# A change to a kernel

A Trainium2 kernel in raw Bass. Each change is traced through the code before it is run; then its result is given, and at the end why.

## The inputs

From the reference program:

~~~python
D_MODEL = 1024
BATCH = 1
SEQ = 256
DEPTH = 2
DEC_BATCH = 8
DEC_SEQ = 8
PAST_LEN = 2048
PAGE_SIZE = 128
BRANCH_W = D_MODEL
N_BRANCH = 3
D_FF = ((8 * D_MODEL // 3 + 127) // 128) * 128
CHUNK = 128
EPS = 1e-6
RET_HEADS = 8
RET_DK = BRANCH_W // RET_HEADS
RET_DV = BRANCH_W // RET_HEADS
RET_GN_EPS = 1e-5
ROPE_BASE = 10000.0
SSM_HEADDIM = 64
SSM_HEADS = BRANCH_W // SSM_HEADDIM
SSM_GROUPS = 2
SSM_STATE = 128
CONV_W = 4
CONV_DIM = BRANCH_W + 2 * SSM_GROUPS * SSM_STATE
RWKV_HEADDIM = 64
RWKV_HEADS = BRANCH_W // RWKV_HEADDIM
LORA_W = 64
LORA_A = 64
LORA_G = 128
RWKV_PROJ = 3 * BRANCH_W + LORA_W + LORA_A + LORA_G
RWKV_GN_EPS = 64e-5
N_MEM = 256
X_HEADS = 4
X_HEAD_DIM = D_MODEL // X_HEADS
RET_PROJ = 4 * BRANCH_W
SSM_PROJ = BRANCH_W + CONV_DIM + SSM_HEADS
GATE_PROJ = N_BRANCH * D_MODEL
PROJ = RET_PROJ + SSM_PROJ + RWKV_PROJ + GATE_PROJ
PROJ_SPLITS = [RET_PROJ, RET_PROJ + SSM_PROJ, RET_PROJ + SSM_PROJ + RWKV_PROJ]
~~~

The reference program's inputs, by name, type and shape:

~~~text
x_prompt: float32 [1, 256, 1024]
x_sample: float32 [8, 8, 1024]
mem_prompt: float32 [1, 256, 1024]
state_ret: float32 [2, 8, 8, 128, 128]
state_ssm: float32 [2, 8, 16, 64, 128]
state_conv: float32 [2, 8, 3, 1536]
state_rwkv: float32 [2, 8, 16, 64, 64]
state_shift: float32 [2, 8, 1, 3328]
cache_mem_k: float32 [2, 8, 256, 4, 256]
cache_mem_v: float32 [2, 8, 256, 4, 256]
ffa_norm: float32 [2, 1024]
ffa_w1: float32 [2, 1024, 2816]
ffa_w3: float32 [2, 1024, 2816]
ffa_w2: float32 [2, 2816, 1024]
mix_norm: float32 [2, 1024]
w_in: float32 [2, 1024, 13072]
ssm_conv_w: float32 [2, 4, 1536]
ssm_conv_b: float32 [2, 1536]
ssm_dt_bias: float32 [2, 16]
ssm_a_log: float32 [2, 16]
ssm_d: float32 [2, 16]
ssm_norm: float32 [2, 1024]
rwkv_mu: float32 [2, 3328]
rwkv_w0: float32 [2, 1024]
rwkv_w_w2: float32 [2, 64, 1024]
rwkv_a0: float32 [2, 1024]
rwkv_w_a2: float32 [2, 64, 1024]
rwkv_w_g2: float32 [2, 128, 1024]
rwkv_k_k: float32 [2, 1024]
rwkv_k_a: float32 [2, 1024]
rwkv_r_k: float32 [2, 16, 64]
rwkv_lnx_g: float32 [2, 1024]
rwkv_lnx_b: float32 [2, 1024]
w_branch: float32 [2, 3, 1024, 1024]
w_out: float32 [2, 1024, 1024]
xattn_norm: float32 [2, 1024]
mem_norm: float32 [2, 1024]
xattn_wq: float32 [2, 1024, 1024]
xattn_wk: float32 [2, 1024, 1024]
xattn_wv: float32 [2, 1024, 1024]
xattn_wo: float32 [2, 1024, 1024]
ffb_norm: float32 [2, 1024]
ffb_w1: float32 [2, 1024, 2816]
ffb_w3: float32 [2, 1024, 2816]
ffb_w2: float32 [2, 2816, 1024]
final_norm: float32 [1024]
~~~

## The kernel

This version passes the check below. Parts that the changes do not touch are left out, as marked.

~~~python
from contextlib import ExitStack, nullcontext
import math
import numpy as np
import concourse.bass as bass
from concourse import mybir
from concourse.alu_op_type import AluOpType as ALU
F32, F32R = mybir.dt.float32, mybir.dt.float32r
ACT = mybir.ActivationFunctionType
AX_X = mybir.AxisListType.X
P = 128
D = 1024
KT = D // P
L = 2
TP = 256
NS, SL = 8, 8
# ... lines 16 to 22 left out
NX = 4
CB = 12
RT = 26
C64 = 64
NCH = TP // C64
LEVELS = 5
# ... lines 29 to 32 left out
PF = {}
# ... lines 34 to 51 left out
AHEAD = 2
# ... lines 53 to 60 left out
RANK = {_p: _i for _i, _p in enumerate(SPLIT)}
# ... lines 62 to 67 left out
def constants():
# ... lines 69 to 74 left out
    pos = np.concatenate([np.arange(TP), np.tile(PAST + np.arange(SL), NS)]).astype(np.float32)
    fr = np.float32(10000.0) ** (-np.arange(64, dtype=np.float32) / np.float32(64))
    ang = (pos[None, :] * fr[:, None].astype(np.float32)).astype(np.float32)
    c["cos"] = np.tile(np.cos(ang), (2, 1))
    c["sin"] = np.concatenate([np.sin(ang), -np.sin(ang)])
    c["eps"] = np.tile([[EPS, RET_EPS, RWKV_EPS, 10 * np.log(2)]], (P, 1))
# ... lines 81 to 95 stand in the diff
    c["seqcol"] = two(np.arange(64)[:, None] // SL == np.arange(NS)[None, :])
    seqrow = (np.arange(NS)[:, None] == np.arange(64)[None, :] // SL)
# ... lines 98 to 104 stand in the diff
    c["reset64"] = np.tile(r, (P, 1))
    r = np.ones(T)
    r[:TP:P] = 0
    r[TP::SL] = 0
# ... lines 109 to 133 left out
class Marks:
    def __init__(self, sem, names):
        self.sem = sem
        self.value = {n: i + 1 for i, n in enumerate(names)}
        self.hits = 0
        assert len(self.value) == len(names)
    def hit(self, name):
        self.hits += 1
        assert self.value[name] == self.hits, (name, self.value[name], self.hits)
        return self.hits
class Engine:
    def __init__(self, eng, own):
        self.eng, self.own, self.n = eng, own, 0
    def __call__(self, ins):
        self.n += 1
        ins.then_inc(self.own, 1)
        self.eng.wait_ge(self.own, self.n)
    def mark(self, ins, marks, name):
        value = marks.hit(name)
        ins.then_inc(marks.sem, 1)
        self.eng.wait_ge(marks.sem, value)
    def wait(self, marks, name):
        self.eng.wait_ge(marks.sem, marks.value[name])
    def restart(self):
        self.eng.sem_clear(self.own)
        self.n = 0
NORMS = ["ffa", "mix", "mem", "xattn", "ffb"]
SUMS = ["mix", "mem", "xattn", "ffb"]
PAIRS = {"ffa": "ffa13", "mix": "rwkv", "ret": "ret_out", "ssd": "ssd_out", "rwkv": "rwkv_out", "out": "out",
         "mem": "memk", "xattn": "xq", "xo": "xo", "ffb": "ffb13"}
PARTS = range(4)
# ... lines 165 to 170 stand in the diff
def two_ahead(first, then, n):
    return [(first, 0), (first, 1)] + [s for b in range(n) for s in ((then, b), (first, b + 2)) if s[1] < n]
def levels_of(c):
    return list(range(1, (SLEVELS if c == NCH else LEVELS) + 1))
def rwkv_steps(engine):
    out = []
    for c in range(NCH + 1):
# ... lines 178 to 202 stand in the diff
    if engine == "P":
        out += [("update", p) for p in range(KT)]
    return out
def ssd_steps(engine):
    out = {"P": ["tok"], "V": ["x", "u", "dt", "small", "tok", (0, "cumd")], "A": ["e", "ln", "exps", "negated"]}[engine]
# ... lines 208 to 228 left out
def ret_steps(engine):
# ... lines 230 to 233 left out
    steps = [(tb, q) for tb in range(3) for q in range(2)]
# ... lines 235 to 243 left out
UNITS = [("p", t, hd) for t in range(2) for hd in range(NX)] + [("s", b, 0) for b in SAMPLES]
def att_steps(engine):
    n, four = len(UNITS), 2 * NX + 3
# ... lines 247 to 263 left out
def build(nc, ins, outs):
    with ExitStack() as ctx:
# ... lines 266 to 277 left out
        omu = ctx.enter_context(nc.sbuf_tensor("omu", [P, RT], F32))
# ... lines 279 to 281 left out
        pendt = ctx.enter_context(nc.sbuf_tensor("chunk_decay", [P, KT * (NCH + NS)], F32))
        gp = ctx.enter_context(nc.psum_tensor("gemm_banks", [P, RING, 512], F32))
        mp = ctx.enter_context(nc.psum_tensor("mixer_banks", [P, 4, 512], F32))
        def bank(k):
            return mp[:, k, :] if k < 4 else gp[:, k - 4, :]
# ... lines 287 to 291 left out
        class Region:
            def __init__(self, at=0, end=AW):
                self.at, self.end = at, end
            def __call__(self, *dims):
                n = math.prod(dims)
                assert self.at + n <= self.end, (self.at, n, self.end)
                v = arena[:, self.at:self.at + n]
                self.at += n
                return split(v, *dims)
        def split(v, *dims):
            if len(dims) < 2:
                return v
            names = "abcdef"[:len(dims)]
            return v.rearrange(f"p ({' '.join(names)}) -> p {' '.join(names)}", **dict(zip(names, dims)))
        def K(name, lo=0, hi=P):
            a, n = CONST[name]
            return const[lo:hi, a:a + n]
        def PR(name, i=0, parts=P):
            a, _ = PF[name]
# ... lines 311 to 313 left out
        def rep(v, n):
            return v.unsqueeze(1).to_broadcast([v.shape[0], n, v.shape[1]])
        def head_rows(hh):
            return slice(64 * hh, 64 * hh + 64)
        def each(v, n):
            return v.unsqueeze(len(v.shape)).to_broadcast([*v.shape, n])
# ... lines 320 to 324 left out
        R = Region(0, X0)
# ... lines 326 to 332 left out
        R = Region(0, X0)
        merged = R(KT, T)
        gtmp = R(2, T)
        R = Region(2 * KT * T, X0)
# ... lines 337 to 342 left out
        R = Region(0, 6 * KT * T)
# ... lines 344 to 348 left out
        R = Region(6 * KT * T + KT * NMEM, X0)
# ... lines 350 to 356 left out
        R = Region()
        mixed = R(RT, T)
        S = split(flat(mixed)[:, 24 * T:24 * T + KT * C64], KT, C64)
        AR = R(KT, NCH + 1, 2, C64)
        assert R.at >= FF_END
        Bt = R(KT, T)
        bd = R(3, KT, 2 * C64)
        assert R.at + FT * T <= X0
        act_high = nc.alloc_sbuf_tensor_at("act_high", [P, FT, T], F32R, offset=arena_at + 4 * R.at)
        Btokbd, Ktokbd = bd[:, 0], bd[:, 2]
        lora_w = split(arena[:, RT * T:RT * T + 2 * D], 2, D)
        gain = split(arena[:, RT * T + 2 * D:RT * T + 2 * D + KT * T], KT, T)
# ... lines 369 to 377 stand in the diff
        pend, pends = split(pendt[:, 0:KT * NCH], KT, NCH), split(pendt[:, KT * NCH:], KT, NS)
        rr, kk_, vv = mixed[:, 0:8], mixed[:, 8:16], mixed[:, 16:24]
        wdad, gd = mixed[:, 24], mixed[:, 25]
        hsrc, hsize = {"rw": Bt}, {"rw": C64, "ret": P}
        def sample_state(b):
            return AR[:, :, b // 2, b % 2]
# ... lines 384 to 386 left out
        R = Region(0, AW - KT * T)
# ... lines 388 to 412 left out
        R = Region(AW - KT * T - CB * (NS + 1) * 3, AW - KT * T)
        conv_s = R(CB, NS, 3)
        R = Region(0, AW - KT * T)
# ... lines 416 to 440 left out
        dma = {n: (sem(n), 16 * c) for n, c in
# ... lines 442 to 449 left out
        final_root, final_inv, final_done = (sem(f"final_{n}") for n in ("root", "inv", "done"))
# ... lines 451 to 467 left out
        rw = {e: marks(f"rwkv_{n}", rwkv_steps(e)) for e, n in (("P", "products"), ("V", "vector"), ("A", "copies"))}
# ... lines 469 to 475 left out
        ss = {e: marks(f"ssd_{n}", ssd_steps(e)) for e, n in (("P", "products"), ("V", "vector"), ("A", "scalar"))}
        rt = {e: marks(f"ret_{n}", ret_steps(e)) for e, n in (("P", "products"), ("V", "vector"), ("A", "scalar"))}
        gate_open = marks("gate_sigmoids", [0, 1, 2])
        at = {e: marks(f"att_{n}", att_steps(e)) for e, n in (("P", "products"), ("V", "vector"), ("A", "scalar"))}
# ... lines 480 to 509 left out
        def _(sp):
            sp.dma_start(x, ins["x"]).then_inc(x_here, 16)
            sp.dma_start(const[:], ins["const"]).then_inc(x_here, 16)
            def load(layer, slot, src, at, wait):
# ... lines 514 to 516 left out
                sp.dma_start(ring[:, slot, 0:n], src[layer, at]).then_inc(w_here[slot], 16)
# ... lines 518 to 520 left out
            with sp.Fori(0, L) as layer:
                at8 = at2 = 0
                filled = []
                for name, count in SEGS:
                    src, at0 = (ins["w2"], at2) if name in ("ffa2", "ffb2") else (ins["w"], at8)
# ... lines 526 to 531 left out
                    done = 0
                    if b == 0:
                        for c in range(RING):
                            load(layer, c, src, c, None)
                        done = RING
# ... lines 537 to 565 left out
        def _(pool):
            def save(dst, src):
                pool.dma_start(dst, src).then_inc(dma["stored"][0], 16)
# ... lines 569 to 581 left out
            with pool.Fori(0, L) as l:
                n = 0
                pool.dma_start(par[:], ins["par"][l]).then_inc(dma["par_here"][0], 16)
                pool.dma_start(sh_in, ins["shift"][l]).then_inc(dma["shift_here"][0], 16)
# ... lines 586 to 588 left out
                pool.wait_ge(n_full.sem, n_full.value[("mix", PARTS[-1])])
                pool.dma_start(lora_w, ins["lora"][l]).then_inc(dma["lora_here"][0], 16)
                pool.dma_start(outs["x"], x).then_inc(dma["x_stored"][0], 16)
                fill("rwkv", AHEAD, RT // 2)
                arrived(pool, l, "x_stored")
                pool.dma_start(conv_s, ins["conv"][l]).then_inc(dma["conv_here"][0], 16)
                fill("rwkv", RT // 2, RT)
                fill("fill_rwkv", 0, AHEAD + 2)
# ... lines 597 to 607 stand in the diff
                    n += save(outs["s_rwkv"][l, b], sample_state(b))
                fill("fill_rwkv", 19, 20)
                first_weights("ssm")
# ... lines 611 to 616 left out
                pool.wait_ge(hn_v.sem, hn_v.value[("rw", "done")])
                pool.dma_start(z, outs["fill"][:, 0:KT]).then_inc(dma["z_back"][0], 16)
                for b in SAMPLES:
                    pool.dma_start(ssS[:, b], ins["ssm"][l, b]).then_inc(dma["ssd_states_here"][0], 16)
                pool.wait_ge(cv_first.sem, cv_first.value[CB - 1])
# ... lines 622 to 626 left out
                pool.wait_ge(ss["V"].sem, ss["V"].value[(1, "state")])
                n += save(outs["p_ssm"][l], sst)
                for t, b in enumerate(IN_PAIRS):
                    if t == NS // 2:
                        pool.wait_ge(ss["V"].sem, ss["V"].value["done"])
                        pool.dma_start(outs["ssd"], rb).then_inc(dma["ssd_stored"][0], 16)
                    pool.wait_ge(ss["V"].sem, ss["V"].value[("updated", t)])
# ... lines 634 to 637 left out
                pool.dma_start(qkvg[:, 16:32], outs["fill"][:, KT:3 * KT]).then_inc(dma["vg_back"][0], 16)
                pool.dma_start(rtab, ins["rettab"]).then_inc(dma["rettab_here"][0], 16)
                for b in SAMPLES:
                    pool.dma_start(Sr[:, b], ins["ret"][l, b]).then_inc(dma["ret_states_here"][0], 16)
                pool.wait_ge(rt["V"].sem, rt["V"].value[(1, 1, "out")])
                n += save(outs["p_ret"][l], Sp)
                for j in range(4):
                    if j == 1:
                        for s in range(STAGES):
                            pool.wait_ge(fill_stored[s], 16 * (FILLED // STAGES))
                        pool.wait_ge(hn_v.sem, hn_v.value[("ret", "done")])
                        pool.dma_start(gates[2], outs["fill"][:, 4 * KT:5 * KT]).then_inc(dma["gates_back"][0], 16)
                        arrived(pool, l, "ssd_stored")
                        arrived(pool, l, "x_stored")
                        pool.dma_start(rb_back, outs["ssd"]).then_inc(dma["ssd_back"][0], 16)
                    pool.wait_ge(rt["V"].sem, rt["V"].value[("update", j)])
                    for b in (j, j + 4):
                        n += save(outs["s_ret"][l, b], Sr[:, b])
                pool.dma_start(gates[1], outs["fill"][:, 3 * KT:4 * KT]).then_inc(dma["gates_back"][0], 16)
                arrived(pool, l, "stored", n)
                pool.dma_start(x, outs["x"]).then_inc(dma["x_back"][0], 16)
                pool.dma_start(mem, ins["mem"]).then_inc(dma["mem_here"][0], 16)
                def load_k(b):
                    pool.dma_start(kc[b], ins["kc"][l, b]).then_inc(dma[f"k_here{b}"][0], 16)
                def load_v(b):
                    pool.dma_start(vc[b], ins["vc"][l, b]).then_inc(dma[f"v_here{b}"][0], 16)
# ... lines 664 to 672 left out
                pool.wait_ge(low_here.sem, low_here.value[("xattn", PARTS[-1])])
# ... lines 674 to 676 left out
                pool.wait_ge(at["P"].sem, at["P"].value[("v", 1)])
# ... lines 678 to 682 left out
                for b in (6, 7):
                    pool.wait_ge(at["P"].sem, at["P"].value[("s", 2 * NX + b - 6)])
                    load_k(b)
                for b in (5, 6, 7):
                    pool.wait_ge(at["P"].sem, at["P"].value[("o", 2 * NX + b - 5)])
# ... lines 688 to 695 left out
        def _(pe):
            mm, tr = nc.tensor.matmul, nc.tensor.transpose
            def projection(seg, n=T, tag=None):
                b, count = BASE[seg], dict(SEGS)[seg]
                def chunk(s, c, first):
                    pe.wait_ge(weights_high, c + (RANK[b] + 1))
                    pe.wait_ge(psum_free, c + (b + 1))
                    slot, dst = (RANK[b] + s) % AHEAD, gp[:, s, 0:n]
# ... lines 704 to 751 left out
            def fill(seg, count):
                for c in range(filled[seg], filled[seg] + count):
# ... lines 754 to 761 left out
                    slot, dst = RANK[pos] % AHEAD, fill_bank(seg, c)
# ... lines 763 to 776 left out
            def second_ff(seg):
                b, g0 = BASE[seg], gate_base[seg]
                for c in range(FT):
# ... lines 780 to 782 left out
                    for j, i, k in here:
# ... lines 784 to 787 left out
                        dst, w = gp[:, i % RING, 0:T], slice(j * P, (j + 1) * P)
# ... lines 789 to 791 left out
                    for j, i, k in here:
                        dst, w = gp[:, i % RING, 0:T], slice(j * P, (j + 1) * P)
# ... lines 794 to 798 left out
            def hit(ins_, m, name):
                ins_.then_inc(m.sem, 1)
                m.hit(name)
            def need(m, name):
                pe.wait_ge(m.sem, m.value[name])
# ... lines 804 to 826 left out
            def gate_chunks(start, end):
                for c in range(start, end):
# ... lines 829 to 831 left out
                    slot, dst = RANK[pos] % AHEAD, gate_bank(c)
# ... lines 833 to 843 left out
            def rwkv():
# ... lines 845 to 849 left out
                need(pre_v, "done")
                V, A, M = rw["V"], rw["A"], rw["P"]
                i2 = K("ident2")
# ... lines 853 to 864 stand in the diff
                    def each_pair(g, name, f):
                        for p in range(4 * g, 4 * g + 4):
                            q = p - 4 * g
                            ins_ = f(p, q)
                        hit(ins_, M, (c, name, g))
                    def view(g, k, lo, n=C64):
                        return bank(4 * g + k)[:, lo:lo + 4 * n].rearrange("p (a b) -> p a b", b=n)
                    for g in GROUPS:
                        if c:
                            need(A, (c - 1, "sa", g))
                        elif g:
                            fill_evacuated("fill_rwkv")
                        for q in range(4):
                            p = 4 * g + q
# ... lines 879 to 921 stand in the diff
                            need(V, (c, ("x", SLEVELS), g))
                            def read(p, q):
                                for b in SAMPLES:
                                    for hh in range(2):
                                        r_ = head_rows(hh)
                                        ins_ = mm(split(view(g, 2, 0, 128)[r_, q], 2, C64)[:, :, b * SL:(b + 1) * SL],
                                                  sample_state(b)[r_, p], AR[r_, p, c, :, b * SL:(b + 1) * SL],
                                                  start=True, stop=True)
                                return ins_
                            each_pair(g, "read", read)
# ... lines 932 to 962 stand in the diff
                    need(V, (NCH, "done", g))
                tile_sums(hn_p, ("rw", "mean"), K("bones"), Bt)
                for p in range(KT):
# ... lines 966 to 976 left out
                        tile_sums(hn_p, ("rw", "var"), K("bones"), E)
# ... lines 978 to 980 left out
            def ssd():
# ... lines 982 to 1008 left out
                def y(tb, q):
                    n = TBS[tb][1]
                    need(V, (tb, "score", q))
                    if tb and q == 0:
                        need(V, (tb - 1, "yf"))
                    for j in range(4):
                        hd = 4 * q + j
                        ins_ = mm(bank((3, 6)[q // 2])[0:n, (hd % 8) * 64:(hd % 8 + 1) * 64], sco[0:n, q % 2, j, 0:n],
                                  xdt[0:n, hd * 64:(hd + 1) * 64], start=True, stop=True)
                    hit(ins_, M, (tb, "y", q))
                def read(tb):
# ... lines 1020 to 1024 left out
                    for g in range(2):
# ... lines 1026 to 1028 left out
                        else:
                            for b in IN_PAIRS:
                                rows = slice(32 * (b // 4), 32 * (b // 4) + 32)
                                ins_ = mm(bank(g)[rows, 0:512], Cm[:, g, b, rows], ssS[:, b, g * 512:(g + 1) * 512],
                                          start=(b % 4 == 0), stop=(b % 4 == 3), tile_position=(0, 32 * (b // 4)),
                                          skip_group_check=True)
# ... lines 1035 to 1101 left out
            def retention():
# ... lines 1103 to 1114 left out
                steps = [(tb, q) for tb in range(3) for q in range(2)]
# ... lines 1116 to 1125 left out
                def out(m):
# ... lines 1127 to 1131 left out
                    for j in range(4):
                        hd = 4 * q + j
                        o = bank(2 + m % 2)[:, j * n:(j + 1) * n]
                        vt = vtk[0:n, tb, hd * P:(hd + 1) * P]
# ... lines 1136 to 1141 left out
                    if tb == 2:
                        need(V, ("read", q))
                        heads4 = bank(2 + m % 2)[:, 0:4 * n].rearrange("p (a b) -> p a b", b=n)
                        for h in range(2):
                            ins_ = mm(heads4[:, :, 32 * h:32 * h + 32], otk[:, q, h * P:(h + 1) * P],
                                      K("ident").rearrange("p (a b) -> p a b", b=32), start=False, stop=True,
                                      skip_group_check=True)
# ... lines 1149 to 1248 left out
                for name, u in att_steps("P"):
# ... lines 1250 to 1285 left out
        def _(act_):
            A_ = Engine(act_, own_act)
            f = nc.scalar.activation
            def need(m, name):
                act_.wait_ge(m.sem, m.value[name])
# ... lines 1291 to 1352 left out
            def fill(seg, count):
                for c in range(filled[seg], filled[seg] + count):
# ... lines 1355 to 1358 left out
                    f(stage[:, i % STAGES], fill_bank(seg, c), ACT.Copy).then_inc(psum_free, 1)
# ... lines 1360 to 1401 left out
            def gate_copy(c):
# ... lines 1403 to 1405 left out
                f(gates[0][:, c], gate_bank(c), ACT.Copy).then_inc(psum_free, 1)
# ... lines 1407 to 1439 left out
            def rwkv():
                fill("fill_rwkv", PREP_FILLS - 4)
                need(pre_v, "done")
                act_.wait_ge(blocks_zeroed, 1)
                V, A, M = rw["V"], rw["A"], rw["P"]
                for c in range(NCH + 1):
# ... lines 1446 to 1476 stand in the diff
                b = BASE["ssm"]
                silus_at = {4: (0,), 5: (1, 2), 6: (3,), **{c: (c - 2,) for c in range(7, 13)}, 13: (11,)}
                silus_at[6] = (3, 4)
                silus_at[7] = (5,)
# ... lines 1481 to 1488 left out
                for c in range(1 + CB):
# ... lines 1490 to 1495 left out
                    else:
                        i = c - 1
                        if i >= 4:
                            act_.wait_ge(cv_a.sem, cv_a.value[i - 4])
# ... lines 1500 to 1562 left out
                for name, u in att_steps("A"):
# ... lines 1564 to 1638 left out
        def _(dve):
            V_ = Engine(dve, own_dve)
            tt, ts, stt = nc.vector.tensor_tensor, nc.vector.tensor_scalar, nc.vector.scalar_tensor_tensor
            copy = nc.vector.tensor_copy
            def need(m, name):
                dve.wait_ge(m.sem, m.value[name])
# ... lines 1645 to 1744 left out
            def rotate(s, i):
                cur, dst, swapped = gp[:, s, 0:T], qkvg[:, i, :], turned[:, s % 2]
# ... lines 1747 to 1750 left out
            def mix_tokens(s, i):
                dst, mu, om = mixed[:, i, :], PR("mu", i), omu[:, i:i + 1]
# ... lines 1753 to 1779 left out
            def prepare_rwkv(c):
# ... lines 1781 to 1806 left out
                if c == 24:
# ... lines 1808 to 1812 left out
                    V_(tt(kk_, kk_, LW, ALU.mult))
                if c == RT - 1:
                    V_.mark(tt(Bt, Bt, Aa, ALU.mult), pre_v, "mixed")
                    need(pre_p, "rks")
                    V_(tt(r0_, b0, v0, ALU.mult))
# ... lines 1818 to 1823 stand in the diff
                for i in range(KT):
# ... lines 1825 to 1830 stand in the diff
                    pre = "s_" if c == NCH else ""
# ... lines 1832 to 1932 stand in the diff
                    if p >= 2:
                        need(M, ("update", p - 2))
                    V_(tt(Vx[:, p % 2], rep(Vc[:, p], NS), each(K("seqcol"), C64), ALU.mult))
                    V_.mark(tt(SAx[:, p % 2], rep(SAc[:, p], NS), each(K("seqcol"), C64), ALU.mult), V, ("only", p))
                need(A, (NCH, "sa", GROUPS[-1]))
# ... lines 1938 to 2105 left out
            def retention():
# ... lines 2107 to 2120 left out
                steps = [(tb, q) for tb in range(3) for q in range(2)]
                def score(m):
# ... lines 2123 to 2128 left out
                    four = lambda v: v.rearrange("p (a b) -> p a b", b=n)
# ... lines 2130 to 2213 left out
                for name, u in att_steps("V"):
# ... lines 2215 to 2309 left out
def kernel(**inputs):
# ... lines 2311 to 2318 left out
    parts = [pair(_chunks(g["ffa_w1"]), _chunks(g["ffa_w3"])),
# ... lines 2320 to 2328 left out
    for name in ("ffa_norm", "mix_norm", "xattn_norm", "ffb_norm", "mem_norm", "ssm_norm", "k_k", "k_a", "r_k",
                 "lnx_g", "lnx_b", "w0", "a0", "mu", "conv_w", "conv_b", "final_norm", "ssm_d"):
        a, n = PF[name]
        src = {"final_norm": lambda: np.tile(g["final_norm"][None], (L, 1)),
# ... lines 2333 to 2362 left out
    ins = {k[3:]: nc.dram_tensor(k, v.shape, F32, kind="ExternalInput").ap() for k, v in arrays.items()}
# ... lines 2364 to 2368 left out
    rw = lambda a: t_(a.reshape(*a.shape[:-3], 2, 64, KT, C64), *range(a.ndim - 3), a.ndim - 1, a.ndim - 3, a.ndim,
                      a.ndim - 2).reshape(*a.shape[:-3], 16, 64, 64)
# ... lines 2371 to 2379 left out
    return tuple(np.ascontiguousarray(r) for r in res)
~~~

## The check

Each version is built for the chip and then run in the instruction-level simulator with its race detector on. The run must end, and the outputs must be finite and agree with the reference within bounds. A version can fail by a data race, a semaphore race, a deadlock, NaN or inf, wrong values, a read of memory that it has not written, or a refusal by the build. The simulator fills memory that was never written with NaN and refuses most reads of bytes that still belong to an earlier tile.

## Change 1, to the kernel above

~~~diff
--- before.py
+++ after.py
@@ -81,15 +81,12 @@
     s, t = np.arange(64)[:, None], np.arange(64)[None, :]
     two = lambda m: np.concatenate([m, m]).astype(np.float64)
     same = s // SL == t // SL
-    c["up"] = two(s < t)
-    c["lo"] = two(s > t)
-    c["upi"] = two(s <= t)
-    c["nupi"] = -two(s <= t)
-    c["s_up"] = two((s < t) & same)
-    c["s_lo"] = two((s > t) & same)
-    c["s_upi"] = two((s <= t) & same)
-    c["s_nupi"] = -two((s <= t) & same)
-    for m in range(LEVELS + 1):
+    first = -two((s // 2 == t // 2) & (s % 2 == 0) & (t % 2 == 1))
+    for pre, own in (("", s >= 0), ("s_", same)):
+        c[pre + "lo"] = two((s > t) & own)
+        c[pre + "xr"] = np.concatenate([first, -two((s <= t) & own)], axis=1)
+        c[pre + "kr"] = np.concatenate([two((s < t) & own), two((s <= t) & own)], axis=1)
+    for m in range(1, LEVELS + 1):
         b = 1 << m
         c[f"nm{m}"] = -two((s // (2 * b) == t // (2 * b)) & (s // b % 2 == 0) & (t // b % 2 == 1))
     c["nm0t"] = -two((s // 2 == t // 2) & (s % 2 == 1) & (t % 2 == 0))
@@ -98,7 +95,7 @@
     c["seqrow"] = np.tile(seqrow.reshape(1, -1), (P, 1))
     c["own4"] = i[:, None] % 32 // SL == np.arange(4)[None, :]
     c["ssdmask"] = (i[:, None] <= i[None, :])
-    c["s_ssdmask"] = np.concatenate([c["s_upi"][:64], np.zeros((64, 64))])
+    c["s_ssdmask"] = np.concatenate([c["s_kr"][:64, 64:], np.zeros((64, 64))])
     r = np.ones(T)
     r[:TP:C64] = 0
     r[TP::SL] = 0
@@ -165,6 +162,7 @@
 SQUARED = {"ffa2": 0, "out": KT, "xo": 2 * KT, "ffb2": 3 * KT}
 ADDED = {"ffa2": "mix", "out": "xattn", "xo": "ffb", "ffb2": "next"}
 GROUPS = (0, 1)
+RHS_AT = (3, 4)
 SAMPLES = list(range(NS))
 IN_PAIRS = [0, 4, 1, 5, 2, 6, 3, 7]
 TBS = [(0, 128), (128, 128), (256, 64)]
@@ -178,25 +176,30 @@
         def add(name, eng):
             if eng == engine:
                 out.extend((c, name, g) for g in GROUPS)
-        add("products", "P")
-        add("masked", "V")
+        if engine == "P":
+            out.extend((c, name, g) for g in GROUPS for name in ("tokens", "products"))
+        if engine == "V":
+            out.extend((c, name, g) for g in GROUPS for name in ("lower", "masked"))
         add("tokens", "A")
+        if c and engine == "A":
+            out.extend((c - 1, "scaled", g) for g in GROUPS)
         for m in levels_of(c):
             add(("ux", m), "P")
             add(("y", m), "V")
             add(("xy", m), "P")
             add(("x", m), "V")
+            if c < NCH and engine == "P" and m in RHS_AT:
+                out.append((c, "rhs", RHS_AT.index(m)))
         if c == NCH:
             add("read", "P")
             add("reads", "V")
-        add("early", "A")
-        if c == NCH:
-            add("cross", "P")
-        add("rhs", "P")
-        add("g", "V")
+            add("rhs", "P")
+        add("g", "A")
         add("solve", "P")
         add("sa", "A")
         add("out", "P")
+        if c < NCH:
+            add("y", "A")
         add("done", "V")
     if engine == "V":
         out += two_ahead("only", "updated", KT)
@@ -369,9 +372,14 @@
         assert RT * T + 2 * D + KT * T <= RT * T + KT * (NCH + 1) * 2 * C64
         r0 = Region(R.at)
         LW, Aa, E, E3 = [r0(KT, T) for _ in range(4)]
-        Xc, XTc, Yc, RBc, RKc, Vc, Gc, SAc, YS, Lc, LkTc, Ktok, Btok = [R(KT, C64) for _ in range(13)]
+        scan_at = R.at
+        XX, KR = R(2, 2, 4, C64), R(KT, 2, C64)
+        RBc, Vc, Gc, SAc, YS, Lc, Ktok, Btok = [R(KT, C64) for _ in range(8)]
+        Ys = R(LEVELS, KT, C64)
+        Xc, XTc = ([XX[:, p // 4, i, p % 4] for p in range(KT)] for i in range(2))
+        LkTc, RKc = ([KR[:, p, i] for p in range(KT)] for i in range(2))
         GSc = Lc
-        samples_xy = Region(R.at - 13 * KT * C64)
+        samples_xy = Region(scan_at)
         Vx, SAx = samples_xy(2, NS, C64), samples_xy(2, NS, C64)
         assert R.at <= AW - KT * T and r0.at <= AW - KT * T
         rw_g = rc
@@ -597,11 +605,13 @@
                 pool.wait_ge(pre_v.sem, pre_v.value["mixed"])
                 pool.dma_start(outs["shift"][l], sh_out).then_inc(dma["shift_stored"][0], 16)
                 fill("fill_rwkv", AHEAD + 2, PREP_FILLS + AHEAD)
-                for g in GROUPS:
-                    pool.wait_ge(rw["V"].sem, rw["V"].value[(NCH - 1, "done", g)])
+                for c in range(NCH):
+                    for g in GROUPS:
+                        pool.wait_ge(rw["V"].sem, rw["V"].value[(c, "done", g)])
+                    for b in (2 * c, 2 * c + 1):
+                        pool.dma_start(sample_state(b), ins["rwkv"][l, b]).then_inc(dma["rwkv_states_here"][0], 16)
+                pool.wait_ge(rw["A"].sem, rw["A"].value[(NCH - 1, "scaled", GROUPS[-1])])
                 n += save(outs["p_rwkv"][l], S)
-                for b in SAMPLES:
-                    pool.dma_start(sample_state(b), ins["rwkv"][l, b]).then_inc(dma["rwkv_states_here"][0], 16)
                 fill("fill_rwkv", PREP_FILLS + AHEAD, 19)
                 pool.wait_ge(rw["V"].sem, rw["V"].value[("updated", KT - 1)])
                 for b in SAMPLES:
@@ -853,12 +863,12 @@
                 def heads(dst, w, src, start=True, stop=True):
                     for hh in range(2):
                         r_ = head_rows(hh)
-                        ins_ = mm(dst[r_], w[r_], src[r_], start=start, stop=stop)
+                        ins_ = mm(dst[r_], w[r_], src[r_], start=start, stop=stop, skip_group_check=not start)
                     return ins_
-                def crossed(dst, w, src):
+                def crossed(dst, w, src, start=True, stop=True):
                     for hh in range(2):
                         r_ = head_rows(hh)
-                        ins_ = mm(dst[head_rows(1 - hh)], w[r_], src[r_], start=True, stop=True)
+                        ins_ = mm(dst[head_rows(1 - hh)], w[r_], src[r_], start=start, stop=stop, skip_group_check=not stop)
                     return ins_
                 for c in range(NCH + 1):
                     tc = slice(c * C64, (c + 1) * C64)
@@ -879,43 +889,51 @@
                             heads(view(g, 2, 0)[:, q], AR[:, p, c, 0], Bt[:, p, tc])
                             crossed(view(g, 3, 0)[:, q], vv[:, p, tc], i2)
                             heads(view(g, 2, 256)[:, q], Bt[:, p, tc], i2)
-                            crossed(view(g, 3, 256)[:, q], kk_[:, p, tc], i2)
+                            ins_ = crossed(view(g, 3, 256)[:, q], kk_[:, p, tc], i2)
+                        hit(ins_, M, (c, "tokens", g))
                         if c:
                             need(V, (c - 1, "done", g))
+                            need(A, (c - 1, "y", g))
                         def products(p, q):
                             ar = AR[:, p, c].rearrange("p a b -> p (a b)")
                             heads(view(g, 0, 0, 128)[:, q], Bt[:, p, tc], ar)
                             return crossed(view(g, 1, 0, 128)[:, q], kk_[:, p, tc], ar)
                         each_pair(g, "products", products)
-                    def early(g, p, q, steps):
-                        for step in steps:
-                            if step == "g":
-                                ins_ = crossed(view(g, 3, 256)[:, q], LkTc[:, p], Vc[:, p])
-                            if step == "y":
-                                ins_ = crossed(view(g, 1, 0)[:, q], Vc[:, p], RKc[:, p])
-                            if step == "state":
-                                ins_ = crossed(view(g, 0, 0)[:, q], Ktok[:, p], Vc[:, p])
-                        return ins_
+                    def rhs(g):
+                        gv, yv, state = view(g, 0, 256), view(g, 1, 256), view(g, 0, 0)
+                        pairs = [(q, 4 * g + q) for q in range(4)]
+                        for q, p in pairs:
+                            crossed(gv[:, q], LkTc[p], Vc[:, p], start=(q == 0), stop=False)
+                            crossed(yv[:, q], Vc[:, p], RKc[p], start=(q == 0), stop=False)
+                        for q, p in pairs if c < NCH else []:
+                            crossed(state[:, q], Ktok[:, p], Vc[:, p], start=False, stop=False)
+                        if c and c < NCH:
+                            need(A, (c - 1, "scaled", g))
+                        for q, p in pairs:
+                            if c < NCH:
+                                ins_ = heads(gv[:, q], AR[:, p, c, 0], S[:, p], start=False)
+                            else:
+                                ins_ = heads(gv[:, q], GSc[:, p], i2, start=False)
+                        hit(ins_, M, (c, "rhs", g))
+                        for q, p in pairs if c < NCH else []:
+                            heads(yv[:, q], S[:, p], AR[:, p, c, 1], start=False, stop=False)
                     for m in levels_of(c):
                         for g in GROUPS:
                             if m == 1:
                                 need(A, (c, "tokens", g))
-                            if (m, g) == (5, 0):
-                                need(A, (c, "early", 0))
                             need(V, (c, "masked", g) if m == 1 else (c, ("x", m - 1), g))
-                            each_pair(g, ("ux", m), lambda p, q: heads(view(g, 3, 0)[:, q], Lc[:, p], Xc[:, p]))
+                            each_pair(g, ("ux", m), lambda p, q: heads(view(g, 3, 0)[:, q], Lc[:, p], Xc[p]))
                         for g in GROUPS:
                             need(V, (c, ("y", m), g))
                             def xy(p, q):
-                                ins_ = heads(view(g, 2, 0)[:, q], XTc[:, p], Yc[:, p])
-                                if (m, g) == (4, 0):
-                                    early(g, p, q, ("g", "y"))
-                                if (m, g) == (5, 1):
-                                    ins_ = early(g, p, q, ("g", "y"))
+                                Y = Ys[:, m - 1, p]
+                                ins_ = heads(view(g, 2, 0)[:, q], XTc[p], Y)
                                 if m < levels_of(c)[-1]:
-                                    ins_ = heads(view(g, 2, 256)[:, q], Yc[:, p], XTc[:, p])
+                                    ins_ = heads(view(g, 2, 256)[:, q], Y, XTc[p])
                                 return ins_
                             each_pair(g, ("xy", m), xy)
+                        if c < NCH and m in RHS_AT:
+                            rhs(RHS_AT.index(m))
                     if c == NCH:
                         arrived(pe, layer, "rwkv_states_here")
                         for g in GROUPS:
@@ -932,31 +950,18 @@
                     if c == NCH:
                         for g in GROUPS:
                             need(V, (c, "reads", g))
-                            each_pair(g, "cross", lambda p, q: early(g, p, q, ("g", "y")))
+                            rhs(g)
                     for g in GROUPS:
                         if c < NCH:
                             need(V, (c, ("x", LEVELS), g))
-                        need(A, (c, "early", g))
-                        def rhs(p, q):
-                            d = view(g, 3, 0)[:, q]
-                            if c == NCH:
-                                return heads(d, GSc[:, p], i2)
-                            ins_ = heads(d, AR[:, p, c, 0], S[:, p])
-                            early(g, p, q, ("state",))
-                            return ins_
-                        each_pair(g, "rhs", rhs)
-                    for g in GROUPS:
-                        need(V, (c, "g", g))
-                        each_pair(g, "solve", lambda p, q: heads(view(g, 2, 0)[:, q], Xc[:, p], Gc[:, p]))
+                        need(A, (c, "g", g))
+                        each_pair(g, "solve", lambda p, q: heads(view(g, 2, 0)[:, q], Xc[p], Gc[:, p]))
                     for g in GROUPS:
                         need(A, (c, "sa", g))
                         def out(p, q):
-                            y = view(g, 1, 256)[:, q]
+                            ins_ = heads(view(g, 1, 256)[:, q], SAc[:, p], RBc[:, p], start=False)
                             if c < NCH:
-                                heads(y, S[:, p], AR[:, p, c, 1], stop=False)
-                            ins_ = heads(y, SAc[:, p], RBc[:, p], start=(c == NCH))
-                            if c < NCH:
-                                ins_ = heads(view(g, 0, 256)[:, q], Btok[:, p], SAc[:, p])
+                                ins_ = heads(view(g, 0, 0)[:, q], Btok[:, p], SAc[:, p], start=False)
                             return ins_
                         each_pair(g, "out", out)
                 for g in GROUPS:
@@ -1446,31 +1451,37 @@
                     tc = slice(c * C64, (c + 1) * C64)
                     if c == 0:
                         fill("fill_rwkv", 4)
+                    def four(g, k, lo):
+                        return bank(4 * g + k)[:, lo:lo + 256].rearrange("p (a b) -> p a b", b=64)
                     for g in GROUPS:
-                        need(M, (c, "products", g))
+                        need(M, (c, "tokens", g))
                         gs = slice(4 * g, 4 * g + 4)
-                        b3 = bank(4 * g + 3)
-                        vt, kt = (b3[:, a:a + 256].rearrange("p (a b) -> p a b", b=64) for a in (0, 256))
-                        A_(f(Vc[:, gs], vt, ACT.Copy))
+                        vt, kt, bt = four(g, 3, 0), four(g, 3, 256), four(g, 2, 256)
+                        f(Vc[:, gs], vt, ACT.Copy)
                         if c < NCH:
-                            A_.mark(f(Ktok[:, gs], kt, ACT.Copy), A, (c, "tokens", g))
+                            f(Ktok[:, gs], kt, ACT.Copy)
+                            need(V, (c, "lower", g))
+                            A_.mark(f(Btok[:, gs], bt, ACT.Copy, scale=-1.0), A, (c, "tokens", g))
                         else:
-                            A_(f(Ktokbd[0:64, gs, 64:128], kt[0:64], ACT.Copy))
-                            A_.mark(f(Ktokbd[64:128, gs, 0:64], kt[64:128], ACT.Copy), A, (c, "tokens", g))
+                            f(Ktokbd[0:64, gs, 64:128], kt[0:64], ACT.Copy)
+                            f(Ktokbd[64:128, gs, 0:64], kt[64:128], ACT.Copy)
+                            need(V, (c, "lower", g))
+                            f(Btokbd[0:64, gs, 0:64], bt[0:64], ACT.Copy, scale=-1.0)
+                            A_.mark(f(Btokbd[64:128, gs, 64:128], bt[64:128], ACT.Copy, scale=-1.0), A, (c, "tokens", g))
+                    for g in GROUPS if c else ():
+                        need(V, (c - 1, "done", g))
+                        for p in range(4 * g, 4 * g + 4):
+                            ins_ = f(S[:, p], S[:, p], ACT.Copy, scale=pend[:, p, c - 1:c])
+                        A_.mark(ins_, A, (c - 1, "scaled", g))
                     for g in GROUPS:
-                        gs = slice(4 * g, 4 * g + 4)
-                        b3, b1 = (bank(4 * g + k)[:, a:a + 256].rearrange("p (a b) -> p a b", b=64) for k, a in ((3, 256), (1, 0)))
-                        if c < NCH:
-                            need(M, (c, ("xy", 4 + g), g))
-                            A_(f(Gc[:, gs], b3, ACT.Copy))
-                            A_.mark(f(Bt[:, gs, tc], b1, ACT.Copy), A, (c, "early", g))
-                        else:
-                            need(M, (c, "cross", g))
-                            A_.mark(f(Gc[:, gs], b3, ACT.Copy), A, (c, "early", g))
+                        need(M, (c, "rhs", g))
+                        A_.mark(f(Gc[:, 4 * g:4 * g + 4], four(g, 0, 256), ACT.Copy), A, (c, "g", g))
                     for g in GROUPS:
                         need(M, (c, "solve", g))
-                        sa = bank(4 * g + 2)[:, 0:256].rearrange("p (a b) -> p a b", b=64)
-                        A_.mark(f(SAc[:, 4 * g:4 * g + 4], sa, ACT.Copy), A, (c, "sa", g))
+                        A_.mark(f(SAc[:, 4 * g:4 * g + 4], four(g, 2, 0), ACT.Copy), A, (c, "sa", g))
+                    for g in GROUPS if c < NCH else ():
+                        need(M, (c, "out", g))
+                        A_.mark(f(Bt[:, 4 * g:4 * g + 4, tc], four(g, 1, 256), ACT.Copy), A, (c, "y", g))
                 rw_headnorm(E, E3, K("eps")[:, 2:3])
             def ssm_columns():
                 V, A = ss["V"], ss["A"]
@@ -1818,6 +1829,10 @@
                     V_.mark(tt(r1_, b1, v1, ALU.mult), pre_v, "bonus")
                     arrived(dve, layer, "x_stored")
                     arrived(dve, layer, "shift_stored")
+            def strided(v, *dims, skip=0):
+                return bass.AP(tensor=v.tensor, offset=v.offset + skip, ap=[list(v.ap[0])] + [list(d) for d in dims])
+            def halves(name):
+                return split(K(name), 2, C64).unsqueeze(1).to_broadcast([P, 4, 2, C64])
             def rwkv():
                 V, A, M = rw["V"], rw["A"], rw["P"]
                 V_.mark(nc.vector.memset(S, 0.0), pre_v, "done")
@@ -1825,6 +1840,7 @@
                     V_(stt(rr[:, i], rr[:, i], PR("lnx_b", i), rw_g[:, i], ALU.add, ALU.mult))
                 for i in range(KT):
                     V_(ts(rw_g[:, i], rw_g[:, i], PR("lnx_g", i), None, ALU.mult))
+                V_(nc.vector.memset(Ys, 0.0))
                 dve.wait_ge(blocks_zeroed, 1)
                 for c in range(NCH + 1):
                     tc = slice(c * C64, (c + 1) * C64)
@@ -1832,101 +1848,51 @@
                     lv = levels_of(c)
                     def bv(g, k, lo, n=C64):
                         return bank(4 * g + k)[:, lo:lo + 4 * n].rearrange("p (a b) -> p a b", b=n)
+                    def start_l(g):
+                        need(M, (c, "tokens", g))
+                        V_(tt(Lc[:, 4 * g:4 * g + 4], bv(g, 2, 0), rep(K(pre + "lo"), 4), ALU.mult))
+                        V_.mark(tt(XX[:, g, 1], bv(g, 2, 0), rep(K("nm0t"), 4), ALU.mult), V, (c, "lower", g))
                     def start_x(g):
-                        gs = slice(4 * g, 4 * g + 4)
                         need(M, (c, "products", g))
-                        V_(tt(Xc[:, gs], bv(g, 0, 0, 128)[:, :, 0:64], rep(K("nm0"), 4), ALU.mult))
-                        V_(tt(Lc[:, gs], bv(g, 2, 0), rep(K(pre + "lo"), 4), ALU.mult))
-                        V_.mark(tt(Xc[:, gs], Xc[:, gs], rep(K("ident2"), 4), ALU.add), V, (c, "masked", g))
-                    def start_xt(g):
-                        gs = slice(4 * g, 4 * g + 4)
-                        V_(tt(XTc[:, gs], bv(g, 2, 0), rep(K("nm0t"), 4), ALU.mult))
-                        bt = bv(g, 2, 256)
-                        if c < NCH:
-                            V_(ts(Btok[:, gs], bt, -1.0, None, ALU.mult))
-                        else:
-                            for hh in range(2):
-                                r_ = head_rows(hh)
-                                V_(ts(Btokbd[r_, gs, r_], bt[r_], -1.0, None, ALU.mult))
-                        V_(tt(XTc[:, gs], XTc[:, gs], rep(K("ident2"), 4), ALU.add))
-                    def mask_rb(g):
-                        gs = slice(4 * g, 4 * g + 4)
-                        V_(tt(RBc[:, gs], bv(g, 0, 0, 128)[:, :, 64:128], rep(K(pre + "nupi"), 4), ALU.mult))
-                    def mask_rk(g):
-                        gs = slice(4 * g, 4 * g + 4)
-                        V_(tt(RKc[:, gs], bv(g, 1, 0, 128)[:, :, 64:128], rep(K(pre + "upi"), 4), ALU.mult))
-                    def mask_lk(g):
-                        gs = slice(4 * g, 4 * g + 4)
-                        V_(tt(LkTc[:, gs], bv(g, 1, 0, 128)[:, :, 0:64], rep(K(pre + "up"), 4), ALU.mult))
+                        xr = strided(XX[:, g, 0, 0], (C64, 4), (RBc[:, 4 * g].offset - XX[:, g, 0, 0].offset, 2), (1, C64))
+                        V_(tt(xr, split(bank(4 * g)[:, 0:512], 4, 2, C64), halves(pre + "xr"), ALU.mult))
+                        x8 = XX[:, g].rearrange("p a b c -> p (a b) c")
+                        V_.mark(tt(x8, x8, rep(K("ident2"), 8), ALU.add), V, (c, "masked", g))
+                    def mask_kr(g):
+                        V_(tt(KR[:, 4 * g:4 * g + 4], split(bank(4 * g + 1)[:, 0:512], 4, 2, C64), halves(pre + "kr"), ALU.mult))
                     def y(m, g):
-                        gs = slice(4 * g, 4 * g + 4)
+                        b = 1 << m
                         need(M, (c, ("ux", m), g))
-                        V_.mark(tt(Yc[:, gs], bv(g, 3, 0), rep(K(f"nm{m}"), 4), ALU.mult), V, (c, ("y", m), g))
+                        dst, u, mask = (strided(v, (step, 4), (2 * b, 32 // b), (1, b), skip=b) for v, step in (
+                            (Ys[:, m - 1, 4 * g], C64), (bank(4 * g + 3), C64), (K(f"nm{m}"), 0)))
+                        V_.mark(tt(dst, u, mask, ALU.mult), V, (c, ("y", m), g))
                     def x(m, g):
-                        gs = slice(4 * g, 4 * g + 4)
+                        b = 1 << m
                         need(M, (c, ("xy", m), g))
-                        if m < lv[-1]:
-                            V_(tt(XTc[:, gs], XTc[:, gs], bv(g, 2, 256), ALU.add))
-                        V_.mark(tt(Xc[:, gs], Xc[:, gs], bv(g, 2, 0), ALU.add), V, (c, ("x", m), g))
-                    start_x(0)
-                    start_xt(0)
-                    start_x(1)
-                    y(1, 0)
-                    start_xt(1)
-                    y(1, 1)
-                    x(1, 0)
-                    x(1, 1)
-                    y(2, 0)
-                    mask_rb(0)
-                    y(2, 1)
-                    mask_rk(0)
-                    x(2, 0)
-                    x(2, 1)
-                    if c < NCH:
-                        y(3, 0)
-                        mask_lk(0)
-                        y(3, 1)
-                        mask_rb(1)
-                        x(3, 0)
-                        x(3, 1)
-                        y(4, 0)
-                        mask_rk(1)
-                        y(4, 1)
-                        mask_lk(1)
-                        x(4, 0)
-                        x(4, 1)
-                        y(5, 0)
-                        y(5, 1)
-                        x(5, 0)
-                        x(5, 1)
-                    else:
-                        mask_lk(0)
-                        mask_rb(1)
-                        mask_rk(1)
-                        mask_lk(1)
+                        parts = ((256 - b, 2), (2 * b, 128 // b), (1, b)) if m < lv[-1] else ((2 * b, 128 // b), (1, b))
+                        old, more = (strided(v, *parts, skip=b) for v in (XX[:, g, 0, 0], bank(4 * g + 2)))
+                        V_.mark(tt(old, old, more, ALU.add), V, (c, ("x", m), g))
+                    for g in GROUPS:
+                        start_l(g)
+                        start_x(g)
+                    for m in lv:
+                        for g in GROUPS:
+                            y(m, g)
+                        if m <= 2:
+                            mask_kr(m - 1)
+                        for g in GROUPS:
+                            x(m, g)
                     if c == NCH:
                         for g in GROUPS:
                             need(M, (c, "read", g))
                             rd = bv(g, 2, 0, 128)
-                            V_(copy(YS[:, 4 * g:4 * g + 4], rd[:, :, 64:128]))
-                            V_.mark(copy(GSc[:, 4 * g:4 * g + 4], rd[:, :, 0:64]), V, (c, "reads", g))
-                    if c == NCH:
-                        for g in GROUPS:
-                            gs = slice(4 * g, 4 * g + 4)
-                            need(M, (c, "cross", g))
-                            V_(tt(YS[:, gs], YS[:, gs], bv(g, 1, 0), ALU.add))
-                    for g in GROUPS:
-                        need(M, (c, "rhs", g))
-                        need(A, (c, "early", g))
-                        V_.mark(tt(Gc[:, 4 * g:4 * g + 4], Gc[:, 4 * g:4 * g + 4], bv(g, 3, 0), ALU.add), V, (c, "g", g))
+                            V_(copy(GSc[:, 4 * g:4 * g + 4], rd[:, :, 0:64]))
+                            V_.mark(copy(YS[:, 4 * g:4 * g + 4], rd[:, :, 64:128]), V, (c, "reads", g))
                     for g in GROUPS:
                         gs = slice(4 * g, 4 * g + 4)
                         need(M, (c, "out", g))
                         if c < NCH:
-                            V_(tt(S[:, gs], S[:, gs], bv(g, 0, 256), ALU.add))
-                            V_(tt(Bt[:, gs, tc], Bt[:, gs, tc], bv(g, 1, 256), ALU.add))
-                            V_(tt(S[:, gs], S[:, gs], bv(g, 0, 0), ALU.add))
-                            V_.mark(tt(S[:, gs], S[:, gs], each(pend[:, gs, c], C64), ALU.mult), V, (c, "done", g))
+                            V_.mark(tt(S[:, gs], S[:, gs], bv(g, 0, 0), ALU.add), V, (c, "done", g))
                         else:
                             V_.mark(tt(Bt[:, gs, tc], YS[:, gs], bv(g, 1, 256), ALU.add), V, (c, "done", g))
                 def only(p):
~~~

### Trace

1. The hunks, in order.
- Constants: `up/upi/nupi/nm0` give way to 128-column `xr`, `kr`; `s_ssdmask` is taken from `s_kr[:64, 64:]`.
- `RHS_AT = (3, 4)`.
- `rwkv_steps`: new marks P `tokens`, V `lower`, A `scaled`, `g`, `y`; `early`, `cross` and V `g` are dropped.
- Arena: `XX`, `KR`, eight tiles and `Ys`; `samples_xy` starts at `scan_at`.
- Pool: states load into `AR[:, :, c]` after V `(c,"done")`; `S` is saved after A `(NCH-1,"scaled",1)`.
- PE: `tokens` mark, new `rhs(g)` in banks 4g and 4g+1, accumulation with `start=False`.
- ACT: `Btok` copies, scaling of `S`, copies to `Gc` and `Bt`.
- DVE: `strided`, `halves`, memset of `Ys`, and `start_l`, `start_x`, `mask_kr`, `y`, `x` rewritten.

2. Do the mark lists match the order of the hits? `Marks.hit` asserts it.
- P, c<4: tokens0, products0, tokens1, products1, then ux and xy per level, rhs0 after level 3, rhs1 after level 4, solve, out. The code hits them in this order.
- V: lower0, masked0, lower1, masked1, y, x, reads, done. This matches.
- A: tokens, `(c-1,"scaled")`, g, sa, y. This matches.

3. Which `scaled` marks exist? With NCH = 256/64 = 4 and c running 0..4, `if c and engine == "A"` yields `(0..3,"scaled",g)`. The pool waits on `A.value[(NCH - 1, "scaled", GROUPS[-1])]` = `(3,"scaled",1)`, which is in the list, so the build finds the key.

4. When is `(3,"scaled",1)` hit? The loop `for g in GROUPS if c else ()` marks `(c - 1, "scaled", g)`, so it falls in ACT's trip c = 4. Before it ACT needs M `(4,"tokens",g)`, V `(4,"lower",g)` and V `(3,"done",g)`.

5. Do those waits depend on the pool? PE at c = 4 needs A `(3,"sa",g)` for the token products, then V `(3,"done")` and A `(3,"y")` for `products`. `arrived(pe, layer, "rwkv_states_here")` comes later, and the pool issues all eight loads before its `scaled` wait. V `(4,"lower",1)` follows `start_x(0)`, which needs `(4,"products",0)`, already covered. The chain resolves. The places where PE and ACT call `fill("fill_rwkv", …)` beyond those printed are left out, so the pool's later fill is not traced.

6. Is the early state load ordered? `sample_state(2c)` and `(2c+1)` are `AR[:, :, c, 0/1]`. PE reads `AR[:, p, c]` in tokens, products and `rhs`. The last reads, `heads(yv…, AR[:, p, c, 1])`, precede `out`, and the Trainium skill's page on PSUM states that matmuls start and complete in program order. V `done` waits on `out`, and the pool waits on both groups. Closed by `(c,"done",g)`.

7. Banks 4g+2 and 4g+3 at `tokens`. V reads bank 4g+2 in `start_l`; ACT reads `bt` in that bank only after `need(V, (c,"lower",g))`. ACT alone reads bank 4g+3. PE next writes both after `need(A, (c,"tokens",g))` at m = 1. The unwrapped copies to `Vc` and `Ktok` precede the marked copy on ACT's queue and write different tiles.

8. PE token writes at c+1 wait only on A `(c,"sa",g)`. V's `x(5,g)` read of bank 4g+2 came before `solve`, and `y(5,g)` came before `xy`. Both banks are free.

9. `rhs(0)` is issued after xy level 3 and writes banks 0 and 1. It reads `KR`, `Vc` and `Ktok`. V read bank 0 in `start_x(0)` and bank 1 in `mask_kr(0)`, which runs at m = 1 after `y(1,·)`. PE has waited on `(c,("y",3),g)`, which V reaches later with every instruction self-waited. `mask_kr(1)` runs at m = 2, and `rhs(1)` follows level 4. At c = 4 `rhs` follows `reads`; `SLEVELS` is left out, but the old schedule ran levels 1 and 2 there, so both masks are made.

10. Is there a conflict after the `rhs` mark? ACT then reads `four(g,0,256)` in bank 4g. The trailing `heads(yv…)` write bank 4g+1, a different bank. PE writes bank 4g again in `out` after A `sa`, which follows A `g`. After `out`, V reads bank 4g and ACT reads bank 4g+1, or at c = 4 V alone reads bank 4g+1. `products` of the next chunk waits on V `done` and A `y`. No two engines meet in a bank.

11. Written-bits. The same page states that a starting matmul clears the whole bank on the quadrants it writes. At q = 0 `crossed(gv…, start=True)` writes partitions 64–127, then 0–63, clearing bank 4g on both halves; `yv` does the same for bank 4g+1. Pairs q = 1..3 and `state` (columns 0–255) find clear bits and overwrite. `heads(gv, AR, S)`, `heads(yv, S, AR)` and both `out` products then add. No other start touches those banks until `products`. The sums are G = LkT·V + A·S, y = V·RK + S·R + SA·RB and state = K·V + B·SA, as before. Whether the check accepts the q = 0 `heads` continuation is not shown.

12. `S` across engines. V `done` adds the state, ACT scales after V `(c-1,"done",g)` with `pend[:, p, c-1:c]`, and PE reads after `(c-1,"scaled",g)`. The next V add follows `out`, hence `rhs`, hence `scaled`. At c = 4 V writes no `S`. The arithmetic (S + state)·pend is unchanged. The four scaling copies write disjoint `S[:, p]`.

13. `Bt[:, gs, tc]` is overwritten by ACT after `out`; PE last read that chunk in `products`. The closing `tile_sums` on `Bt` follows `need(A,(3,"y",g))` in PE's order.

14. The strided patterns.
- `xr`: steps (64,4), (Δ,2), (1,64). `XX` and `KR` take 1024 elements each, so Δ = 2048 + 256g − 512g = 2048 or 1792, inside the arena row and the 16-bit step.
- `y`, m = 1: b = 2, 16 runs of 2 at columns 2,3,6,7…62,63. For m = 5 it is one run at 32–63. These are exactly the columns where `nm{m}` is non-zero.
- `x`, first part: odd blocks over 256 columns, where X·Y is non-zero. Second part: skip b + (256 − b) = 256, the even blocks of the XT half, where the transpose is non-zero. `XX[:, g]` holds X at 0–255 and XT at 256–511, as bank 4g+2 does.
- Each `tt` has one PSUM input.

15. `Ys` zeros. The memset runs in each `rwkv()` call after the `pre_v "done"` mark. The region overlays `LW…E3`: 6144 + 2560 = 8704 elements against 4·8·320 = 10240, so the tiles lie within `r0` and the space does not grow. V's memset follows its own preparation. The last readers of that overlay on other engines are in lines left out. PE reads `Ys` only after V `y`. Each level has its own slice, so the even blocks stay zero.

16. `Vx` and `SAx` take 2048 elements, exactly `XX` and `KR`. `only` follows V `(4,"done")`, which follows the last PE reads of both. `Vc` and `SAc` lie beyond them.

17. The Trainium skill's page on VectorE warns that a same-engine read after a write needs a semaphore. In `start_x` the add on `x8` reads the `xr` and `start_l` results, and both writes are self-waited by `V_`. ACT's unwrapped copies to `Vc`, `Ktok`, `Ktokbd` and `Btokbd` read PSUM and write tiles that ACT does not read back.

18. Weighing. The printed lines show no cycle, no shared bank and no wrong sum. The riskiest new access is ACT's read of `gv` in bank 4g while PE continues; it is closed because the trailing products target bank 4g+1 and `out` waits on `need(A, (c,"sa",g))`. The remaining doubt lies in the unseen fill schedule, the overlay under `Ys` and the group check. The forecast is a pass.

Verdict before the run: it passes the check (chance of passing: 66 in 100).

### Result

The version failed with a data race.

~~~text
PsumBankConflict: PSUM bank conflict (core 0): PE WRITE(mixer_banks) and the earlier PE WRITE(mixer_banks) both use PSUM bank 4, partitions 0-31, and nothing orders them: the earlier instruction is PE instruction #2873 and engine PE is only synchronized with PE instructions through #2817. PSUM collision: two Tensor Engine matmuls from different row tiles (stationary operands at SBUF partitions 64 and 0, tiling mode 64x64) write the same PSUM bank quadrant (partitions 0-63 and 0-63) without ordering. The PE array runs different row tiles of one tiling mode concurrently; on trn2 this is NRT error 1004 (PSUM_COLLISION) at 4 or more fp32 columns per matmul and silently wrong sums at 1-2 columns.
Prior Instruction I-4229 :  PE Matmult out=[dt.float32@mixer_banks_set+192:[[2048, 64], [1, 64]]] in=[dt.float32@arena_set+2258752:[[34952, 64], [1, 64]], dt.float32@arena_set+2261312:[[34952, 64], [1, 64]]] start_tensor_calc=False stop_tensor_calc=False tile_size=(64, 64) tile_position=(64, 0) 
Current Instruction I-4230 :  PE Matmult out=[dt.float32@mixer_banks_set+256:[[2048, 64], [1, 64]]] in=[dt.float32@arena_set+7680:[[34952, 64], [1, 64]], dt.float32@arena_set+8320:[[34952, 64], [1, 64]]] start_tensor_calc=False stop_tensor_calc=True tile_size=(64, 64) tile_position=(0, 0) 
~~~

## Trying a fix

The message names two matmuls in mixer bank 0 (PSUM bank 4), partitions 0-63. Offset 192 is `state[:, 3]`: `crossed` sends stationary rows 64-127 to partitions 0-63. Offset 256 is `gv[:, 0]`: `heads` sends rows 0-63 there. The latter's inputs, at 7680 (24·320, `S`) and 8320 (26·320, `AR`), fix it as group 0, chunk 0. The change's `rhs(g)` issues them with no completion wait between; even `scaled` in later chunks does not follow this `crossed`. Queue order cannot separate row tiles, so step 10, which watched only different engines, missed it. The same slip stands between crossed and straight `yv` in bank 4g+1, and at chunk 4 for `gv`. A repair can wait for all crossed products before either accumulation; one mark inside `rhs` covers every case and keeps the accumulation in PSUM.

~~~diff
--- before.py
+++ after.py
@@ -190,9 +190,10 @@
             add(("x", m), "V")
             if c < NCH and engine == "P" and m in RHS_AT:
-                out.append((c, "rhs", RHS_AT.index(m)))
+                out.extend((c, name, RHS_AT.index(m)) for name in ("crossed", "rhs"))
         if c == NCH:
             add("read", "P")
             add("reads", "V")
-            add("rhs", "P")
+            if engine == "P":
+                out.extend((c, name, g) for g in GROUPS for name in ("crossed", "rhs"))
         add("g", "A")
         add("solve", "P")
@@ -905,7 +906,9 @@
                         for q, p in pairs:
                             crossed(gv[:, q], LkTc[p], Vc[:, p], start=(q == 0), stop=False)
-                            crossed(yv[:, q], Vc[:, p], RKc[p], start=(q == 0), stop=False)
+                            ins_ = crossed(yv[:, q], Vc[:, p], RKc[p], start=(q == 0), stop=False)
                         for q, p in pairs if c < NCH else []:
-                            crossed(state[:, q], Ktok[:, p], Vc[:, p], start=False, stop=False)
+                            ins_ = crossed(state[:, q], Ktok[:, p], Vc[:, p], start=False, stop=False)
+                        hit(ins_, M, (c, "crossed", g))
+                        need(M, (c, "crossed", g))
                         if c and c < NCH:
                             need(A, (c - 1, "scaled", g))
~~~

The mark rides on the last crossed matmul, and PE matmuls complete in program order, so the wait covers both banks before any `heads` write. `out` was already ordered through `rhs`, `g`, `solve` and `sa`. Ten marks are added, in the order `rhs` hits them, and the wait is on an earlier PE instruction, so it adds no cycle. Values and written-bits stay as they were. A fault in later chunks or under the `Ys` overlay could still appear; a pass is likelier. Chance of passing: 76 in 100.

The patched version passed the check.

The run confirms that one completed PE mark between the crossed and straight products orders both banks in every chunk; the patched version was not run on a chip. This cures the fault and keeps the change's PSUM accumulation. It gives up issuing the two sets back to back. The `yv` and chunk 4 parts share that wait, and no run tested them alone. Nothing printed shows another place to mend.

## Why change 1 failed

The rule is in the message and in the Trainium skill's "PSUM — Partial Sum Buffer", which agree: different row tiles of one tiling mode must not write one bank quadrant at the same time, even at disjoint columns, and software must order them. With 64 columns a chip is exposed to error 1004 too (not run).

The kernel before the change sent back-to-back `heads` and `crossed` to different banks, or put a wait such as `need(A, (c, "early", 0))` between them.

The trace in hindsight. Step 10 closed with "No two engines meet in a bank", and step 18 turned that into "no shared bank", which is false. Both assumed that a bank conflict needs two engines.

Step 11 visited the exact matmuls. It noted that `crossed` "writes partitions 64–127, then 0–63" and that `heads(gv, AR, S)` adds onto the sums, but it checked only the written-bits and never asked which row tile each matmul used.

The printed helpers show it: `mm(dst[head_rows(1 - hh)], w[r_], …)` against `mm(dst[r_], w[r_], …)`. The PSUM page that steps 6 and 11 cited carries this warning. Step 6 took from it that matmuls complete in program order, which does not settle two row tiles in one bank.

The counts in steps 14 to 16 hold, and the patched version passed without a second fault.

To carry over. When a change merges tiled matmuls into one PSUM bank, list for each pair with no completion wait between them, neighbours or not, the stationary operand's start partition and the output's bank and quadrant. Different row tiles of one tiling mode that write the same bank quadrant need such a wait, direct or through another engine, or an explicit drain, although both run on PE.
